# A change to a kernel

A Trainium2 kernel in raw Bass. Each change is traced through the code before it is run; then its result is given, and at the end why.

## The inputs

From the reference program:

~~~python
D_MODEL = 1024
BATCH = 1
SEQ = 512
DEPTH = 1
N_META = 16
BLOCK = 128
PAD = BLOCK - N_META
HEAD_DIM = 64
N_HEADS_A = 8
N_KV_A = 2
GROUP_A = N_HEADS_A // N_KV_A
WINDOW = 128
N_HEADS_B = 8
T5_BUCKETS = 32
T5_MAX_DIST = 128
PEER_HEADS = 8
PEER_NKEYS = 128
PEER_EXPERTS = PEER_NKEYS * PEER_NKEYS
PEER_DQ = 256
PEER_TOPK = 16
PEER_CHUNK = 128
LN_EPS = 1e-5
NEG = -1e30
DEEPNORM_ALPHA = (2 * DEPTH) ** 0.25
DEEPNORM_BETA = (8 * DEPTH) ** -0.25
FORGET_BIAS = 3.0
W_QA = N_HEADS_A * HEAD_DIM
W_KA = N_KV_A * HEAD_DIM
W_B = N_HEADS_B * HEAD_DIM
IN_SIZES = (W_QA, W_KA, W_KA, W_B, W_B, W_B, N_HEADS_B, D_MODEL, D_MODEL)
IN_VALUE_COLS = (False, False, True, False, False, True, False, False, False)
IN_COLS = W_QA + 2 * W_KA + 3 * W_B + N_HEADS_B + 2 * D_MODEL
kernel_name = 'hybrid_swa_fox_peer_block'
_drawn_inputs = setup_inputs
def setup_inputs(seed: int = 0) -> dict:
    key = jax.random.key(seed)
    ks = jax.random.split(key, 24)
    f32 = jnp.float32
    D = D_MODEL
    beta = DEEPNORM_BETA
    nrm = lambda k, shape, s: jax.random.normal(k, shape, f32) * s
    x = nrm(ks[0], (BATCH, SEQ, D), 1.0)
    meta_tokens = nrm(ks[1], (N_META, D), 1.0)
    emb_ln_g = 1.0 + nrm(ks[2], (D,), 0.02)
    emb_ln_b = nrm(ks[3], (D,), 0.02)
    rel_bias = nrm(ks[4], (T5_BUCKETS, N_HEADS_A), 0.5)
    in_keys = jax.random.split(ks[5], len(IN_SIZES))
    w_in = jnp.concatenate(
        [nrm(kk, (DEPTH, D, n), D ** -0.5 * (beta if isv else 1.0))
         for kk, n, isv in zip(in_keys, IN_SIZES, IN_VALUE_COLS)], axis=-1)
    b_in = nrm(ks[6], (DEPTH, IN_COLS), 0.02)
    f0 = W_QA + 2 * W_KA + 3 * W_B
    b_in = b_in.at[:, f0:f0 + N_HEADS_B].add(FORGET_BIAS)
    attn_sinks = nrm(ks[7], (DEPTH, N_HEADS_A), 0.5)
    w_pa = nrm(ks[8], (DEPTH, W_QA, D), W_QA ** -0.5 * beta)
    w_pb = nrm(ks[9], (DEPTH, W_B, D), W_B ** -0.5 * beta)
    w_o = nrm(ks[10], (DEPTH, D, D), D ** -0.5 * beta)
    ln1_g = 1.0 + nrm(ks[11], (DEPTH, D), 0.02)
    ln1_b = nrm(ks[12], (DEPTH, D), 0.02)
    peer_wq = nrm(ks[13], (DEPTH, D, PEER_HEADS * PEER_DQ), D ** -0.5)
    peer_subkeys = nrm(ks[14], (DEPTH, PEER_HEADS, 2, PEER_NKEYS, PEER_DQ // 2), (PEER_DQ // 2) ** -0.5)
    peer_u = nrm(ks[15], (DEPTH, PEER_EXPERTS, D), D ** -0.5 * beta)
    peer_v = nrm(ks[16], (DEPTH, PEER_EXPERTS, D), beta)
    ln2_g = 1.0 + nrm(ks[17], (DEPTH, D), 0.02)
    ln2_b = nrm(ks[18], (DEPTH, D), 0.02)
    return {'x': x, 'meta_tokens': meta_tokens, 'emb_ln_g': emb_ln_g, 'emb_ln_b': emb_ln_b,
            'rel_bias': rel_bias, 'w_in': w_in, 'b_in': b_in, 'attn_sinks': attn_sinks,
            'w_pa': w_pa, 'w_pb': w_pb, 'w_o': w_o, 'ln1_g': ln1_g, 'ln1_b': ln1_b,
            'peer_wq': peer_wq, 'peer_subkeys': peer_subkeys, 'peer_u': peer_u, 'peer_v': peer_v,
            'ln2_g': ln2_g, 'ln2_b': ln2_b}
def setup_inputs(seed=0):
    import zlib
    import numpy as np
    out = dict(_drawn_inputs(seed))
    spreads = {}
    factors = {'meta_tokens': 21.143,
     'rel_bias': 3.852,
     'attn_sinks': 64.0,
     'ln2_g': 8.243,
     'ln2_b': 8.334}
    for name, (base, spread) in spreads.items():
        noise = np.random.default_rng([zlib.crc32(name.encode()), seed]).standard_normal(out[name].shape)
        drawn = base * np.exp(spread * noise) if base else spread * noise
        out[name] = __import__('jax').numpy.asarray(drawn.astype(out[name].dtype))
    for name, factor in factors.items():
        out[name] = (out[name] * factor).astype(out[name].dtype)
    return out
~~~

## The kernel

This version passes the check below. Parts that the changes do not touch are left out, as marked.

~~~python
from contextlib import ExitStack
import numpy as np
import concourse.bass as bass
from concourse import mybir
P = 128
D = 1024
SEQ = 512
META = 16
COLS = SEQ + META
HALF = COLS // 2
KT = D // P
NBLK = SEQ // P
HEADS = 8
HD = 64
NKEYS = 128
TOPK = 16
# ... lines 17 to 22 left out
RING = 4
N_PROJ = 19
# ... lines 25 to 28 left out
FIRST_MERGE = N_PROJ
N_GATE = 2 * (KT - 1)
# ... lines 31 to 35 left out
UNITS = 2 * NBLK * HEADS
# ... lines 37 to 41 left out
CHUNK = 8
BATCHES = DENSE // CHUNK
STORED = 16
STORES = DENSE // STORED
STORE_PARTS = 4
VGROUP = 8
GATHERS = 7
SLOTS = HEADS * TOPK
# ... lines 50 to 58 left out
SEARCHES = sorted([(FIRST_PQ + 4 + 2 * h, FIRST_PQ + 5 + 2 * h, 0, h) for h in range(HEADS)] +
# ... lines 60 to 73 left out
COEF = 16
def items_per_step():
    vector = [1.16] * (2 * NKEYS)
    for first, second in zip(UNIT_FIRST, UNIT_SECOND):
# ... lines 78 to 81 left out
    for at in DECODE:
# ... lines 83 to 85 left out
    for at in BATCH_AT:
        vector[at] += 2.55 if at > TURN[-1] else 1.85
        tensor[at + 3] += 0.95
    for s in range(NKEYS - AHEAD, 2 * NKEYS - AHEAD):
        vector[s] += 1.02
    for at in TURN[1:]:
        vector[at + 1] += 0.7
    share = 0.98
    while True:
        counts, room = [0] * (2 * NKEYS), 0.0
        for s in range(9, 2 * NKEYS - 4):
            room += share * tensor[s] - vector[s]
            most = 1 if NKEYS - 22 <= s < NKEYS + 6 else 2
            while room > 0 and counts[s] < most and sum(counts) < len(ITEMS):
                counts[s] += 1
                room -= 1.22 if ITEMS[sum(counts) - 1][0] == DOT else 1.29
            room = min(room, 1.2)
        if sum(counts) == len(ITEMS):
# ... lines 104 to 118 left out
class Chain:
    def __init__(self, eng, sem):
        self.eng, self.sem, self.n, self.past = eng, sem, 0, 0
    def mark(self, ins):
        ins.then_inc(self.sem, 1)
        self.n += 1
    def settle(self):
        self.eng.wait_ge(self.sem, self.n + self.past)
# ... lines 127 to 129 left out
    def link(self, ins):
        self.mark(ins)
        self.settle()
    def loop(self, i, each):
        self.start, self.each, self.past = self.n, each, i * each
    def end(self, times):
        assert self.n - self.start == self.each, (self.n - self.start, self.each)
        self.n = self.start + self.each * times
        self.past = 0
# ... lines 139 to 146 stand in the diff
        return [(0, META, None), (META, P, 0)] if n == 0 else [(0, P, n - 1), (P, P, n)]
    return [(0, META, None)] + [(META + P * b, P, b) for b in range(n + 1)]
def width_of(u):
    c, k, _ = pieces_of(u)[-1]
    return c + k
PAIRED = UNITS // 2
STEPS = [(u, u + 1) for u in range(0, PAIRED, 2)] + [(u,) for u in range(PAIRED, UNITS)]
N_STEPS = len(STEPS)
def placed(s):
    return [(u, i * width_of(u)) for i, u in enumerate(STEPS[s])]
def pieces_at(s):
    return [(u, first + c, keys, b) for u, first in placed(s) for c, keys, b in pieces_of(u)]
def has_meta(s):
    return sum(b is None for _, _, _, b in pieces_at(s))
TILES = [4] * 14 + [3] * 2 + [2] * 16 + [2, 2, 2, 2, 1, 1, 0, 0] + [0, 0, 0, 0, 2, 2, 2, 2]
def tiles_before(s):
    return sum(TILES[:s])
# ... lines 164 to 169 stand in the diff
          w_pq, subkeys, u_exp, v_exp, u_rows, norm_rows, out):
    ctx = ExitStack()
    with ctx:
        def sem(name):
            return ctx.enter_context(nc.semaphore(name))
        def place(stack, **specs):
            return [stack.enter_context(nc.sbuf_tensor(n, s, t)) for n, (s, t) in specs.items()]
        cst, ncol, bcol = place(ctx, cst=([P, C_COLS], F32), ncol=([P, 4 * KT], F32), bcol=([P, N_PROJ + 16], F32))
        raw, hi, lo = place(ctx, raw=([P, RING, D], F32), hi=([P, RING, D], F32R), lo=([P, RING, D], F32R))
        with ExitStack() as s:
            tok, gain_shift = place(s, tok=([P, NBLK, D], F32), gain_shift=([P, 2, D], F32))
        hT_hi, hT_lo = place(ctx, hT_hi=([P, KT, COLS], F32R), hT_lo=([P, KT, COLS], F32R))
# ... lines 182 to 186 left out
        one = cst[:, C_ONE:C_ONE + 1]
        spare, = place(ctx, spare=([P, 1], F32))
        with ExitStack() as s:
            biasA, qaT = place(s, biasA=([P, HEADS, 2 * P], F32), qaT=([P, 4, SEQ], F32))
        with ExitStack() as s:
            late_gates, = place(s, late_gates=([P, N_GATE // 2, SEQ], F32))
        acc, = place(ctx, acc=([P, KT, SEQ], F32))
        with ExitStack() as s:
            xin, xT = place(s, xin=([P, 5, D], F32), xT=([P, 2, COLS], F32))
            stats, mv, rs = place(s, stats=([P, 5, 12], F32), mv=([P, 5, 2], F32), rs=([P, 4, 5], F32))
        with ExitStack() as s:
            vT, logf = place(s, vT=([P, 5, COLS], F32), logf=([HEADS, 6, COLS], F32))
        with ExitStack() as s:
            oT_hi, oT_lo = place(s, oT_hi=([P, 2, 4, SEQ], F32R), oT_lo=([P, 2, 4, SEQ], F32R))
            with ExitStack() as t:
# ... lines 202 to 208 stand in the diff
                    relb, buck, wrow = place(v, relb=([BUCKETS, HEADS], F32), buck=([BUCKETS, 3 * P], F32),
                                             wrow=([HEADS, 2, 3 * P], F32))
                early_gates, = place(t, early_gates=([P, N_GATE // 2, SEQ], F32))
            gate, mix = place(s, gate=([P, 2, 2, SEQ], F32), mix=([P, 2, 2, SEQ], F32))
            m_hi, m_lo = place(s, m_hi=([P, KT, SEQ], F32R), m_lo=([P, KT, SEQ], F32R))
        with ExitStack() as s:
            diag, unit_h = place(s, diag=([P, 2 * NBLK, P], F32), unit_h=([P, 2, SEQ], F32))
            stats1, mv1, rs1 = place(s, stats1=([P, NBLK, 24], F32), mv1=([P, NBLK, 2], F32), rs1=([P, 5, NBLK], F32))
        with ExitStack() as s:
# ... lines 218 to 246 left out
            with ExitStack() as t:
                act_t, act_hi, act_lo = place(t, act_t=([P, RING, DENSE], F32), act_hi=([P, RING, DENSE], F32R),
                                              act_lo=([P, RING, DENSE], F32R))
                gate_even, _, gate_odd = place(t, gate_even=([P, STORES, VGROUP * STORED], F32),
# ... lines 251 to 255 left out
        psS = ctx.enter_context(nc.psum_tensor("psS", [P, 2, 2 * SEQ], F32))
        psT = ctx.enter_context(nc.psum_tensor("psT", [P, 2 * SEQ], F32))
        psO = ctx.enter_context(nc.psum_tensor("psO", [P, 2, SEQ], F32))
        banks = [psS[:, 0, 0:SEQ], psS[:, 0, SEQ:], psS[:, 1, 0:SEQ], psS[:, 1, SEQ:],
                 psT[:, 0:SEQ], psT[:, SEQ:], psO[:, 0, :], psO[:, 1, :]]
# ... lines 261 to 264 left out
        wide = [psS[:, 0, :], psS[:, 1, :], psT[:, :], psO[:, :, :].rearrange("p o q -> p (o q)")]
        w_dram = nc.dram_tensor("w_dram", [P, HEADS, 3 * P], F32).ap()
        c_dram = nc.dram_tensor("c_dram", [HEADS, COLS], F32).ap()
# ... lines 268 to 270 left out
        idx_dram = nc.dram_tensor("idx_dram", [EXTRA, SLOTS], U32).ap()
        g_dram = nc.dram_tensor("g_dram", [EXTRA, SLOTS], F32).ap()
        v_rows = v_exp.rearrange("b a d -> (b a) d")
        cst_in, bias_in, x_in, keys_in = sem("cst_in"), sem("bias_in"), [sem(f"x_in{t}") for t in range(5)], sem("keys_in")
        landed = [sem(f"landed{r}") for r in range(RING)]
        hi_done, lo_done, slab_used = sem("hi_done"), sem("lo_done"), sem("slab_used")
        std_done, norm_done, turned, xT_done, hT_hi_done, hT_lo_done = (
            sem("std_done"), sem("norm_done"), sem("turned"), sem("xT_done"), sem("hT_hi_done"), sem("hT_lo_done"))
        evacuated = sem("evacuated")
        z_done, soft_done, c_done, c_out, ck_in, c_turned = (
# ... lines 281 to 288 stand in the diff
        r_done, h_done = sem("r_done"), sem("h_done")
        r_turned, r_stats_done, var1_done, std1_done = sem("r_turned"), sem("r_stats_done"), sem("var1_done"), sem("std1_done")
        rs1_done, diag_done, shift_done, spread_done, unit_done = (
            sem("rs1_done"), sem("diag_done"), sem("shift_done"), sem("spread_done"), sem("unit_done"))
        ones_set = sem("ones_set")
        sk_hi_done, sk_done, pq_hi_done, pq_lo_done, sc_mm, sc_done = (
            sem("sk_hi_done"), sem("sk_done"), sem("pq_hi_done"), sem("pq_lo_done"), sem("sc_mm"), sem("sc_done"))
        gelu_done, now_used, decoded = sem("gelu_done"), sem("now_used"), sem("decoded")
        sc_out, now_in = [sem(f"sc_out{r}") for r in range(2)], [sem(f"now_in{r}") for r in range(2)]
        gelu_out = [sem(f"gelu_out{r}") for r in range(RING)]
        less_done, g_exp_done, g_done, idx_turned, gT_hi_done, idx_done = (
            sem("less_done"), sem("g_exp_done"), sem("g_done"), sem("idx_turned"), sem("gT_hi_done"), sem("idx_done"))
        hotAB_done, hot_done, hot_lo_done = sem("hotAB_done"), sem("hot_done"), sem("hot_lo_done")
        G_mm, G_act = sem("G_mm"), sem("G_act")
        more_out, more_idx_in, more_g_in = sem("more_out"), sem("more_idx_in"), sem("more_g_in")
        repeated = sem("repeated")
        gates_out = [sem(f"gates_out{r}") for r in range(2)]
        gel_in_s, gate_in_s = [sem(f"gel_in{r}") for r in range(RING)], [sem(f"gate_in{r}") for r in range(2)]
        act_done, ahi_done, alo_done = sem("act_done"), sem("ahi_done"), sem("alo_done")
        row_turned, row_done = sem("row_turned"), sem("row_done")
        gat_in, item_done, coef_done = [sem(f"gat_in{r}") for r in range(GATHERS)], sem("item_done"), sem("coef_done")
        v_mm, y_added = sem("v_mm"), sem("y_added")
        out_turned, tok_done, out_sent = sem("out_turned"), sem("tok_done"), sem("out_sent")
        rows_in, var2_done, std2_done = sem("rows_in"), sem("var2_done"), sem("std2_done")
        act_step, dve_step = sem("act_step"), sem("dve_step")
# ... lines 314 to 316 left out
        stores_of = [sum(staging(q) == r for q in range(STORES)) for r in range(2)]
        def slab_source(n):
            if n < FIRST_MERGE:
                return w_proj[n]
            if n < FIRST_OUT:
                return w_merge[n - FIRST_MERGE]
# ... lines 323 to 329 left out
        def load(sp, n):
            if n >= RING:
                sp.wait_ge(lo_done, n - RING + 1)
            sp.dma_start(raw[:, n % RING, :], slab_source(n)).then_inc(landed[n % RING], 16)
        def split_hi(act, n):
            act.wait_ge(landed[n % RING], 16 * (n // RING + 1))
            if n >= RING:
                act.wait_ge(slab_used, n - RING + 1)
            nc.scalar.activation(hi[:, n % RING, :], raw[:, n % RING, :], ACT.Copy).then_inc(hi_done, 1)
        def split_lo(dve, n):
            dve.wait_ge(hi_done, n + 1)
            nc.vector.tensor_tensor(lo[:, n % RING, :], raw[:, n % RING, :], hi[:, n % RING, :].bitcast(F32),
                                    ALU.subtract).then_inc(lo_done, 1)
# ... lines 343 to 350 left out
        def gate_bank(v):
            return psS[:, v % 2, SEQ:] if v < N_GATE - 1 else psO[:, 0, :]
        def gate_input(v):
            half = N_GATE // 2
            return early_gates[:, v, :] if v < half else late_gates[:, v - half, :]
        def exp_count(s):
            return sum(2 if unit_of(u)[0] else 1 for step in STEPS[:s + 1] for u in step)
# ... lines 358 to 360 left out
        def _(sp):
            for t in range(NBLK):
                sp.dma_start(xin[:, t, :], x[t * P:(t + 1) * P, :]).then_inc(x_in[t], 16)
            sp.dma_start(xin[0:META, NBLK, :], meta).then_inc(x_in[NBLK], 16)
            sp.dma_start(cst[:, :], consts).then_inc(cst_in, 16)
            sp.dma_start(ncol[:, :], norm_cols).then_inc(cst_in, 16)
            sp.dma_start(bcol[:, :], b_cols).then_inc(cst_in, 16)
            for n in range(RING):
                load(sp, n)
            sp.dma_start(relb[:, :], rel_bias).then_inc(bias_in, 16)
            sp.dma_start(buck[:, :], buckets).then_inc(bias_in, 16)
            sp.dma_start(wrow[:, 1, :], outside).then_inc(bias_in, 16)
            sp.dma_start(snk[:, 0, :], sinks.partition_broadcast(P)).then_inc(bias_in, 16)
            for n in range(RING, LAST):
                load(sp, n)
                for k in range(NBLK * HEADS):
                    if UNIT_FIRST[k] + 5 == n:
                        _, _, t, h = SEARCHES[k]
# ... lines 379 to 398 left out
                if v == 20:
                    sp.wait_ge(slab_used, FIRST_V)
# ... lines 401 to 407 left out
        def _(pool):
# ... lines 409 to 415 left out
            pool.dma_start(c_dram[:, 0:META], logf[:, 5, SEQ:COLS]).then_inc(c_out, 16)
            pool.dma_start(c_dram[:, META:COLS], logf[:, 5, 0:SEQ]).then_inc(c_out, 16)
# ... lines 418 to 437 left out
        def _(act):
# ... lines 439 to 443 left out
            for k in range(KT):
# ... lines 445 to 447 left out
                nc.scalar.activation(xT[:, k % 2, :], psS[:, k % 2, 0:COLS], ACT.Identity, scale=ncol[:, k:k + 1],
                                     bias=ncol[:, KT + k:KT + k + 1]).then_inc(xT_done, 1)
                act.wait_ge(xT_done, k + 1)
                nc.scalar.activation(hT_hi[:, k, :], xT[:, k % 2, :], ACT.Copy).then_inc(hT_hi_done, 1)
# ... lines 452 to 458 left out
            for b in range(NBLK + 1):
                act.wait_ge(v_turned, b + 1)
                if b < NBLK:
                    nc.scalar.activation(vN[:, b, :], psS[:, b % 2, 0:640], ACT.Copy).then_inc(v_ready, 1)
                else:
                    nc.scalar.activation(vM[:, :], psT[0:META, 0:640], ACT.Copy).then_inc(v_ready, 1)
            for s in range(N_STEPS + 4):
                if s < N_STEPS:
                    act.wait_ge(nmax_done, s + 1)
                    if s >= 2:
                        act.wait_ge(p_turned, s - 1)
                    for u, first in placed(s):
                        window, n, h, tile, half = unit_of(u)
                        if window:
                            nc.scalar.activation(sexp[:, u:u + 1], snk[:, 0, h:h + 1], ACT.Exp,
                                                 bias=nmax[:, u:u + 1]).then_inc(exp_done, 1)
                        cols = slice(first, first + width_of(u))
                        nc.scalar.activation(pexp[:, s % 2, cols], psS[:, s % 2, cols], ACT.Exp,
                                             bias=nmax[:, u:u + 1], accum_out=rsum[:, 0, u:u + 1]).then_inc(exp_done, 1)
                v = slab_ended(s - 1)
                if v is not None:
                    act.wait_ge(slab_used, FIRST_MERGE + v + 1)
                    tile = N_PROJ + 8 * (v % 2) + v // 2
                    nc.scalar.activation(gate_input(v), gate_bank(v), ACT.Identity,
# ... lines 483 to 496 stand in the diff
                w = block_ended(s - 3)
                if w is not None:
                    act.wait_ge(pv_mm, s - 2)
                    nc.scalar.activation(oT_hi[:, w // NBLK, :, (w % NBLK) * P:(w % NBLK + 1) * P],
                                         psO[:, w % 2, :].rearrange("p (t q) -> p t q", t=4),
                                         ACT.Copy).then_inc(o_hi_done, 1)
            for j in range(2):
                split_hi(act, FIRST_MERGE + N_GATE + j + AHEAD)
            for m in range(KT):
# ... lines 506 to 508 left out
                for j in range(2):
                    if m < KT - 1:
                        nc.scalar.activation(gate[:, m % 2, j, :], gate_input(2 * m + j), ACT.Sigmoid).then_inc(gate_done, 1)
                    else:
                        act.wait_ge(slab_used, FIRST_MERGE + N_GATE + j + 1)
                        nc.scalar.activation(gate[:, m % 2, j, :], psS[:, 1, j * SEQ:(j + 1) * SEQ], ACT.Sigmoid,
                                             bias=bcol[:, N_PROJ + 8 * j + m:N_PROJ + 8 * j + m + 1]).then_inc(gate_done, 1)
                act.wait_ge(mix_done, m + 1)
                nc.scalar.activation(m_hi[:, m, :], mix[:, m % 2, 0, :], ACT.Copy).then_inc(m_hi_done, 1)
# ... lines 518 to 522 left out
            for t in range(NBLK):
                nc.scalar.activation(diag[:, NBLK + t, :], ident, ACT.Copy, scale=rs1[:, 4, t:t + 1]).then_inc(shift_done, 1)
# ... lines 525 to 532 left out
            nc.scalar.activation(sk_hi[:, :, :], sk_raw[:, :, :], ACT.Copy).then_inc(sk_hi_done, 1)
            for q in range(N_PQ + 1):
                if q < N_PQ:
                    n = FIRST_PQ + q
                    split_hi(act, n + AHEAD)
                    act.wait_ge(slab_used, n + 1)
                    if q >= 2:
                        act.wait_ge(sc_mm, q - 1)
                    nc.scalar.activation(pq_hi[:, q % 2, :], pq_bank(q), ACT.Copy).then_inc(pq_hi_done, 1)
                if q >= 1:
# ... lines 543 to 545 left out
                    nc.scalar.activation(sc[:, (q - 1) % 2, :], banks[4 + (q - 1) % 4], ACT.Copy).then_inc(sc_done, 1)
# ... lines 547 to 549 left out
            def rows_of_first_block():
# ... lines 551 to 553 left out
                nc.scalar.activation(y_row[:, :], wide[2], ACT.Copy, scale=ALPHA).then_inc(row_done, 1)
# ... lines 555 to 570 left out
            def hot_low_parts(b):
                r, at = b % 2, b * CHUNK % P
# ... lines 573 to 588 left out
            def gelu_of_dots(c):
                act.wait_ge(item_done, DOTS_DONE[COEF * (c + 1) - 1])
                cols = slice(COEF * c, COEF * (c + 1))
                nc.scalar.activation(coef[:, cols], dots[:, cols], ACT.Gelu).then_inc(coef_done, 1)
            def norm_of_row_std(cols):
                nc.scalar.activation(rs2[:, 0, cols], mv2[:, cols, 1], ACT.Sqrt, bias=eps).then_inc(std2_done, 1)
            split_hi(act, FIRST_U + AHEAD)
            act.wait_ge(h_done, KT)
            nc.scalar.activation(y_more[:, :].rearrange("p (k t s) -> p k t s", k=KT, s=PARTS),
                                 acc[:, :, SEQ - EXTRA:SEQ].unsqueeze(3).to_broadcast([P, KT, EXTRA, PARTS]),
                                 ACT.Copy).then_inc(repeated, 1)
            evacuated_batches = stored_parts = gelu_chunks = 0
            for s in range(2 * NKEYS):
                v = s - NKEYS
                if v + AHEAD >= 0 and v + AHEAD < NKEYS:
                    w = v + AHEAD
                    act.wait_ge(act_done, w + 1)
                    if w >= RING:
                        act.wait_ge(slab_used, FIRST_V + w - RING + 1)
                    nc.scalar.activation(act_hi[:, w % RING, :], act_t[:, w % RING, :], ACT.Copy).then_inc(ahi_done, 1)
                if s < NKEYS:
                    act.wait_ge(slab_used, FIRST_U + s + 1)
# ... lines 611 to 622 left out
                if s in TURN:
                    act.wait_ge(idx_turned, TURN.index(s))
                    nc.scalar.activation(gT_hi[:, :], banks[5][:, 0:P], ACT.Copy, scale=GATE_SCALE).then_inc(gT_hi_done, 1)
# ... lines 626 to 646 left out
        def _(dve):
# ... lines 648 to 655 left out
            for t in range(NBLK + 1):
                rows = P if t < NBLK else META
# ... lines 658 to 669 left out
            for t in range(NBLK + 1):
                rows = P if t < NBLK else META
# ... lines 672 to 681 left out
            for n in range(N_PROJ):
                split_lo(dve, n + AHEAD)
                dve.wait_ge(slab_used, n + 1)
# ... lines 685 to 695 left out
                if 1 <= n <= 4 or 7 <= n <= 10:
                    dst = (qaT[:, n - 1, :] if n <= 4 else qbT[:, n - 7, :])
                    V.tensor_scalar(dst, square, bias, HD ** -0.5, ALU.add, ALU.mult).then_inc(evacuated, 1)
                else:
                    dst = kaT[:, :] if n == 5 else vT[:, 0, :] if n == 6 else (
# ... lines 701 to 706 left out
                    else:
                        V.tensor_scalar(halves(dst), ps, bias, None, ALU.add).then_inc(evacuated, 1)
                if n == 3:
# ... lines 710 to 715 left out
                    V.tensor_tensor_scan(logf[:, 5, 0:SEQ], logf[:, 1, 0:SEQ], logf[:, 4, 0:SEQ],
                                         logf[:, 5, COLS - 1:COLS], ALU.mult, ALU.add).then_inc(c_done, 1)
                if n == N_EARLY + 2:
                    dve.wait_ge(bias_in, 64)
                    dve.wait_ge(w_mm, 1)
                    V.tensor_tensor(wrow[:, 0, :], psO[0:HEADS, 0, 0:3 * P], wrow[:, 1, :], ALU.add).then_inc(w_done, 1)
# ... lines 722 to 727 left out
            for s in range(N_STEPS + 5):
                last_step = 1 <= s <= N_STEPS
                if last_step:
                    u0, u1 = STEPS[s - 1][0], STEPS[s - 1][-1] + 1
                def sum_done():
                    if last_step:
                        dve.wait_ge(exp_done, exp_count(s - 1))
# ... lines 735 to 740 left out
                if s < N_STEPS:
                    u, count = STEPS[s][0], len(STEPS[s])
                    window, n, h, tile, half = unit_of(u)
                    L = width_of(u)
                    S = psS[:, s % 2, 0:count * L].rearrange("p (g k) -> p g k", g=count)
                    dve.wait_ge(s_mm, s + 1)
                    if window:
# ... lines 748 to 753 left out
                        V.tensor_tensor(nmax[:, u:u + count], nmax[:, u:u + count], snk[:, 1, h:h + count],
                                        ALU.min).then_inc(nmax_done, 1)
                    else:
# ... lines 757 to 765 left out
                        V.tensor_reduce(nmax[:, u:u + count], S, AX.X, ALU.max, negate=True).then_inc(nmax_done, 1)
# ... lines 767 to 771 left out
                if last_step:
# ... lines 773 to 775 left out
                    ins.then_inc(p_done, 1)
# ... lines 777 to 780 left out
                if w is not None:
                    dve.wait_ge(o_hi_done, w + 1)
                    cols = slice((w % NBLK) * P, (w % NBLK + 1) * P)
                    V.tensor_tensor(oT_lo[:, w // NBLK, :, cols], psO[:, w % 2, :].rearrange("p (t q) -> p t q", t=4),
                                    oT_hi[:, w // NBLK, :, cols].bitcast(F32), ALU.subtract).then_inc(o_lo_done, 1)
            for j in range(2):
                split_lo(dve, FIRST_MERGE + N_GATE + j + AHEAD)
            for m in range(KT):
                split_lo(dve, FIRST_MIX + m + AHEAD)
                dve.wait_ge(slab_used, FIRST_MIX + m + 1)
# ... lines 791 to 808 left out
            for m in range(KT):
# ... lines 810 to 814 left out
                dve.wait_ge(slab_used, FIRST_OUT + m + 1)
# ... lines 816 to 843 left out
            def top_first(k):
                _, _, t, h = SEARCHES[k]
                r = k % 2
                cols = slice(h * TOPK, (h + 1) * TOPK)
                first, second = slice(h * TOPK, h * TOPK + 8), slice(h * TOPK + 8, (h + 1) * TOPK)
# ... lines 849 to 874 left out
            def top_second(k):
                _, _, t, h = SEARCHES[k]
                first, second = slice(h * TOPK, h * TOPK + 8), slice(h * TOPK + 8, (h + 1) * TOPK)
# ... lines 878 to 930 left out
            def gate_weights(t):
# ... lines 932 to 935 left out
                dst = g_row[:, 0:SLOTS] if t == 0 else best[:, t % 2, :]
# ... lines 937 to 958 left out
            def hot(b):
# ... lines 960 to 962 left out
                first = b * CHUNK % P
# ... lines 964 to 975 left out
            def weights_of_dots(c):
# ... lines 977 to 979 left out
                cols = slice(COEF * c, COEF * (c + 1))
                own.mark(V.tensor_tensor(coef[:, cols], coef[:, cols], g_row[:, cols], ALU.mult))
            def item(i):
# ... lines 983 to 999 left out
                if j > 0:
                    dve.wait_ge(item_done, max(a + 1 for a, it in enumerate(ITEMS) if it == (AXPY, j - 1)))
# ... lines 1002 to 1022 left out
            for s in range(2 * NKEYS):
# ... lines 1024 to 1026 left out
                if 0 <= v + AHEAD < NKEYS:
# ... lines 1028 to 1038 left out
                    at = w % VGROUP * STORED
                    V.tensor_tensor(act_t[:, w % RING, :].rearrange("p (q t) -> p q t", t=STORED),
                                    gel_in[:, w % RING, :].rearrange("p (q t) -> p q t", t=STORED),
                                    gate_in[g % 2][:, :, at:at + STORED], ALU.mult).then_inc(act_done, 1)
                if 0 <= v + 2 < NKEYS:
                    w = v + 2
                    dve.wait_ge(ahi_done, w + 1)
                    if w >= RING:
                        dve.wait_ge(slab_used, FIRST_V + w - RING + 1)
# ... lines 1048 to 1070 left out
            def row_var(cols):
                own.settle()
                V.tensor_copy(rs2[:, 1, cols], mv2[:, cols, 1]).then_inc(var2_done, 1)
# ... lines 1074 to 1115 left out
        def _(pe):
            mm, turn = nc.tensor.matmul, nc.tensor.transpose
            def slab(n, slot, out_ap, x_h, x_l, ks, ends=(True, True)):
                for a, (k, kx) in enumerate(ks):
                    wh, wl = slab_parts(slot, k)
                    last = split_product(out_ap, wh, wl, x_h(kx), x_l(kx), ends[0] and a == 0,
                                         ends[1] and a == len(ks) - 1)
                return last
            def tokens(k):
                return hT_hi[:, k, 0:SEQ]
            def tokens_lo(k):
# ... lines 1127 to 1129 left out
            for k in range(KT + 1):
                if k < KT:
# ... lines 1132 to 1139 left out
                    turn(psS[:, k % 2, SEQ:COLS], xin[0:META, NBLK, k * P:(k + 1) * P],
                         ident[0:META, 0:META]).then_inc(turned, 1)
                if k >= 1:
                    j = k - 1
                    if j == 0:
                        pe.wait_ge(lo_done, N_EARLY)
                    pe.wait_ge(hT_lo_done, k)
                    for n in range(N_EARLY):
                        halves = [slice(0, HALF), slice(HALF, COLS)] if n == 0 else [slice(0, SEQ)]
                        for b, cols in enumerate(halves):
                            out_ap = banks[4 + b][:, 0:HALF] if n == 0 else banks[5 + n]
                            last = slab(n, n, out_ap, lambda k: hT_hi[:, k, cols], lambda k: hT_lo[:, k, cols],
                                        [(j, j)], ends=(j == 0, j == KT - 1))
                        if j == KT - 1:
                            last.then_inc(slab_used, 1)
            pe.wait_ge(xT_done, KT)
            for n in range(N_EARLY, N_PROJ):
                pe.wait_ge(lo_done, n + 1)
                if n >= N_EARLY + 2:
                    pe.wait_ge(evacuated, n - 1)
                if n == N_EARLY + 2:
                    pe.wait_ge(bias_in, 64)
                    mm(psO[0:HEADS, 0, 0:3 * P], relb[:, :], buck[:, :], start=True, stop=True).then_inc(w_mm, 1)
                if 1 <= n <= 4 or 7 <= n <= 10:
                    last = slab(n, n % RING, psS[:, n % 2, 0:SEQ], tokens, tokens_lo, all_k)
                else:
                    for b in range(2):
                        half = slice(b * HALF, (b + 1) * HALF)
                        last = slab(n, n % RING, psS[:, n % 2, b * SEQ:b * SEQ + HALF], lambda k: hT_hi[:, k, half],
                                    lambda k: hT_lo[:, k, half], all_k)
                last.then_inc(slab_used, 1)
                if n == 6:
                    pe.wait_ge(c_done, 1)
                    for b in range(NBLK):
                        last = turn(psO[:, 1, b * HEADS:(b + 1) * HEADS], logf[:, 5, b * P:(b + 1) * P],
# ... lines 1175 to 1177 left out
            for b in range(NBLK + 1):
                if 2 <= b < NBLK:
                    pe.wait_ge(v_ready, b - 1)
                for f in range(5):
                    if b < NBLK:
                        last = turn(psS[:, b % 2, f * P:(f + 1) * P], vT[:, f, b * P:(b + 1) * P], ident)
                    else:
                        last = turn(psT[0:META, f * P:(f + 1) * P], vT[:, f, SEQ:COLS], ident)
                last.then_inc(v_turned, 1)
            pe.wait_ge(v_ready, NBLK + 1)
            def key_runs(u):
                runs = []
                for c, width, b in pieces_of(u):
                    k = 0 if b is None else META + b * P
                    if runs and runs[-1][2] == k:
                        runs[-1] = (*runs[-1][:2], k + width)
                    else:
                        runs.append((c, k, k + width))
                c, k0, k1 = runs[-1]
# ... lines 1197 to 1230 stand in the diff
                        pe.wait_ge(pT_done, s - 1)
                        pe.wait_ge(pM_done, max(1, meta_count(s - 2)))
                    at = at_meta = 0
                    for _, c, width, b in pieces_at(s - 1):
                        src = pexp[:, (s - 1) % 2, c:c + width]
                        if b is None:
                            last = turn(psT[0:META, SEQ + at_meta:SEQ + at_meta + P], src, ident)
                            at_meta += P
                        else:
                            last = turn(psT[:, at:at + P], src, ident)
                            at += P
                    last.then_inc(p_turned, 1)
# ... lines 1243 to 1267 stand in the diff
                slab(n, n % RING, psS[:, 1, j * SEQ:(j + 1) * SEQ], tokens, tokens_lo, all_k).then_inc(slab_used, 1)
            pe.wait_ge(o_lo_done, 2 * NBLK)
            for m in range(KT):
                n = FIRST_MIX + m
                pe.wait_ge(lo_done, n + 1)
                if m == 1:
                    pe.wait_ge(gate_in_done, N_GATE)
                if m >= 2:
                    pe.wait_ge(mix_done, m - 1)
                for e in range(2):
                    last = slab(n, n % RING, banks[4 + 2 * (m % 2) + e], lambda k: oT_hi[:, e, k, :],
                                lambda k: oT_lo[:, e, k, :], [(4 * e + k, k) for k in range(4)])
                last.then_inc(slab_used, 1)
            pe.wait_ge(ones_set, 1)
            def turn_sum(k):
# ... lines 1283 to 1285 left out
                for t in range(NBLK):
                    at = (t % 2 * 2 + k % 2) * P
                    last = turn(sum_bank(k // 2, t)[:, at:at + P], acc[:, k, t * P:(t + 1) * P], ident)
# ... lines 1289 to 1291 left out
            for m in range(N_OUT):
                n = FIRST_OUT + m
                pe.wait_ge(lo_done, n + 1)
                if m >= 2:
                    pe.wait_ge(r_done, m - 1)
                for k in range(KT):
                    if m == 0:
                        pe.wait_ge(m_lo_done, k + 1)
                    last = slab(n, n % RING, psS[:, m % 2, 0:SEQ], lambda k: m_hi[:, k, :], lambda k: m_lo[:, k, :],
                                [(k, k)], ends=(k == 0, k == KT - 1))
                last.then_inc(slab_used, 1)
# ... lines 1303 to 1305 left out
            for part, (done, bank) in enumerate(((diag_done, 1), (shift_done, 3))):
                pe.wait_ge(done, NBLK)
                for t in range(NBLK):
                    last = mm(banks[bank][:, t * P:(t + 1) * P], ones[:, :], diag[:, part * NBLK + t, :],
                              start=True, stop=True)
                last.then_inc(spread_done, 1)
            for q in range(3):
                pe.wait_ge(lo_done, FIRST_PQ + q + 1)
            for k in range(KT):
                pe.wait_ge(hT_lo_done, KT + k + 1)
                for q in range(3):
                    n = FIRST_PQ + q
                    last = slab(n, n % RING, pq_bank(q), tokens, tokens_lo, [(k, k)], ends=(k == 0, k == KT - 1))
                    if k == KT - 1:
                        last.then_inc(slab_used, 1)
            for q in range(3, N_PQ + 1):
                if q < N_PQ:
                    n = FIRST_PQ + q
                    pe.wait_ge(lo_done, n + 1)
                    if q >= 4:
                        pe.wait_ge(pq_lo_done, q - 1 if q >= 6 else q - 3)
                    slab(n, n % RING, pq_bank(q), tokens, tokens_lo, all_k).then_inc(slab_used, 1)
# ... lines 1328 to 1341 left out
            def gate_matrices(b):
# ... lines 1343 to 1347 left out
                for c in range(CHUNK):
                    dst = banks[4 + 2 * r + c // 4][:, (c % 4) * P:(c % 4 + 1) * P]
# ... lines 1350 to 1363 left out
            for s in range(NKEYS):
                n = FIRST_U + s
                pe.wait_ge(lo_done, n + 1)
                if s >= RING:
                    pe.wait_ge(gelu_done, s - RING + 1)
                slab(n, n % RING, banks[s % RING][:, 0:DENSE], dense, dense_lo, all_k).then_inc(slab_used, 1)
# ... lines 1370 to 1397 left out
            for v in range(NKEYS - 2):
                pe.wait_ge(lo_done, FIRST_V + v + 1)
# ... lines 1400 to 1402 left out
                last.then_inc(slab_used, 1)
            pe.wait_ge(lo_done, LAST)
# ... lines 1405 to 1440 left out
def kernel(x, meta_tokens, emb_ln_g, emb_ln_b, rel_bias, w_in, b_in, attn_sinks, w_pa, w_pb, w_o,
# ... lines 1442 to 1444 left out
    a = {k: np.asarray(v) for k, v in dict(
        x=x, meta=meta_tokens, eg=emb_ln_g, eb=emb_ln_b, rel=rel_bias, w_in=w_in, b_in=b_in, sinks=attn_sinks, w_pa=w_pa,
        w_pb=w_pb, w_o=w_o, g1=ln1_g, b1=ln1_b, wq=peer_wq, sk=peer_subkeys, u=peer_u, v=peer_v, g2=ln2_g,
        b2=ln2_b).items()}
    order = [h + 4 * s for h in range(4) for s in range(2)]
# ... lines 1450 to 1454 left out
    pick = np.concatenate([np.arange(fb, fb + P)] + [np.arange(qa + h * HD, qa + (h + 1) * HD) for h in order] +
                          [np.arange(ka, ka + 2 * P), np.arange(qb, fb)])
    w_proj = tiles(win[:, pick])
    both = np.stack([tiles(win[:, ga:ga + D]), tiles(win[:, gb:gb + D]),
                     np.concatenate([tiles(a["w_pa"][0].reshape(HEADS, HD, D)[order].reshape(512, D)),
                                     tiles(a["w_pb"][0])], axis=2)], axis=1)
    w_merge = np.concatenate([both[:, :2].reshape(2 * KT, P, D), both[:, 2].reshape(KT, P, D)])
    bias = a["b_in"][0]
    b_cols = np.concatenate([bias[pick], bias[ga:ga + 2 * D]]).reshape(-1, P).T
    norm_cols = np.stack([a[n].reshape(KT, P) for n in ("eg", "eb", "g1", "b1")]).reshape(-1, P).T
# ... lines 1465 to 1471 stand in the diff
        "u_exp": a["u"][0].reshape(NKEYS, NKEYS, KT, P).transpose(1, 3, 2, 0).reshape(NKEYS, P, D),
        "v_exp": a["v"][0].reshape(NKEYS, NKEYS, D).transpose(1, 0, 2),
        "u_rows": a["u"][0].reshape(NKEYS, NKEYS, D).transpose(1, 0, 2).reshape(NKEYS * NKEYS, D),
        "norm_rows": np.stack([a["g2"][0], a["b2"][0]]),
    }
    nc = bacc.Bacc("TRN2", target_bir_lowering=False, num_devices=1)
    arrays, args = {}, []
    for name, v in ins.items():
        v = np.ascontiguousarray(v)
        arrays[f"in_{name}"] = v
# ... lines 1482 to 1486 left out
~~~

## The check

Each version is built for the chip and then run in the instruction-level simulator with its race detector on. The run must end, and the outputs must be finite and agree with the reference within bounds. A version can fail by a data race, a semaphore race, a deadlock, NaN or inf, wrong values, a read of memory that it has not written, or a refusal by the build. The simulator fills memory that was never written with NaN and refuses most reads of bytes that still belong to an earlier tile. The race detector takes semaphore waits and drains, with what follows from them, as order. Queue order serves between TensorE's matmuls and transposes, except in the row-tile case below; on another engine it does not order a compute instruction's write after an earlier compute instruction's read, whatever the distance. It also counts as data races, when nothing orders them, two engines on one PSUM bank and 32-partition quadrant, reads included; two matmuls from different row tiles of one tiling mode into one bank and quadrant; and two Pool instructions in which different Q7 cores both read or both write the same 16 partitions, the cores being counted from each operand's start partition. A wait on an engine's compute instruction covers its earlier compute instructions. Most reads of SBUF or PSUM bytes last written under another tensor's name are refused, padding included.

## Change 1, to the kernel above

~~~diff
--- before.py
+++ after.py
@@ -139,8 +139,7 @@
 def unit_of(u):
     window = u < UNITS // 2
     n, h = (u % (UNITS // 2)) // HEADS, u % HEADS
-    tile, half = (h % 4, h // 4) if window else (h // 2, h % 2)
-    return window, n, h, tile, half
+    return window, n, h, h // 2, h % 2
 def pieces_of(u):
     window, n, _, _, _ = unit_of(u)
     if window:
@@ -164,6 +163,10 @@
 def slab_ended(s):
     done, before = tiles_before(s + 1) // KT, tiles_before(s) // KT
     return done - 1 if 0 <= s < N_STEPS and done > before else None
+def paired_step(s):
+    return len(STEPS[s]) == 1
+def meta_slot(s, i):
+    return (s // 2 % 2, s % 2) if paired_step(s) else (s % 2, i)
 def block_ended(s):
     return STEPS[s][-1] // HEADS if 0 <= s < N_STEPS and STEPS[s][-1] % HEADS == HEADS - 1 else None
 def build(nc, x, meta, consts, buckets, outside, norm_cols, b_cols, rel_bias, sinks, w_proj, w_merge, w_out,
@@ -202,7 +205,7 @@
                 kaT, qbT, kbT = place(t, kaT=([P, COLS], F32), qbT=([P, 4, SEQ], F32), kbT=([P, 4, COLS], F32))
                 vN, vM = place(t, vN=([P, NBLK, 640], F32), vM=([META, 640], F32))
                 ckB, cq = place(t, ckB=([P, HEADS, COLS], F32), cq=([P, NBLK, HEADS], F32))
-                pexp, pT, pM = place(t, pexp=([P, 2, COLS], F32), pT=([P, 2, SEQ], F32), pM=([META, 2, 2, P], F32))
+                pexp, pT, pM = place(t, pexp=([P, 2, COLS], F32), pT=([P, 3, SEQ], F32), pM=([META, 2, 2, P], F32))
                 nmax, rsum, sexp, snk = place(t, nmax=([P, UNITS], F32), rsum=([P, 2, UNITS], F32),
                                               sexp=([P, UNITS], F32), snk=([P, 2, HEADS], F32))
                 with ExitStack() as v:
@@ -281,8 +284,8 @@
             sem("z_done"), sem("soft_done"), sem("c_done"), sem("c_out"), sem("ck_in"), sem("c_turned"))
         w_mm, w_done, w_stored, biasA_in = sem("w_mm"), sem("w_done"), sem("w_stored"), sem("biasA_in")
         v_turned, v_ready = sem("v_turned"), sem("v_ready")
-        s_mm, nmax_done, exp_done, p_done, p_turned, pT_done, pM_done = (
-            sem("s_mm"), sem("nmax_done"), sem("exp_done"), sem("p_done"), sem("p_turned"), sem("pT_done"), sem("pM_done"))
+        s_mm, head_mm, nmax_done, exp_done, p_done, p_turned, pT_done, pM_done = (
+            sem("s_mm"), sem("head_mm"), sem("nmax_done"), sem("exp_done"), sem("p_done"), sem("p_turned"), sem("pT_done"), sem("pM_done"))
         pv_mm, o_hi_done, o_lo_done = sem("pv_mm"), sem("o_hi_done"), sem("o_lo_done")
         gate_in_done = sem("gate_in_done")
         gate_done, mix_done, m_hi_done, m_lo_done = sem("gate_done"), sem("mix_done"), sem("m_hi_done"), sem("m_lo_done")
@@ -483,14 +486,16 @@
                                          bias=bcol[:, tile:tile + 1]).then_inc(gate_in_done, 1)
                 if 1 <= s <= N_STEPS:
                     act.wait_ge(p_turned, s)
-                    if s >= 3:
-                        act.wait_ge(pv_mm, s - 2)
+                    if s >= 4:
+                        act.wait_ge(pv_mm, s - 3)
                     cols = P * sum(b is not None for _, _, _, b in pieces_at(s - 1))
-                    nc.scalar.activation(pT[:, (s - 1) % 2, 0:cols], psT[:, 0:cols], ACT.Copy).then_inc(pT_done, 1)
+                    nc.scalar.activation(pT[:, (s - 1) % 3, 0:cols], psT[:, 0:cols], ACT.Copy).then_inc(pT_done, 1)
                     if has_meta(s - 1):
-                        cols = P * has_meta(s - 1)
-                        nc.scalar.activation(pM[:, (s - 1) % 2, :, :].rearrange("p g q -> p (g q)")[:, 0:cols],
-                                             psT[0:META, SEQ:SEQ + cols], ACT.Copy).then_inc(pM_done, 1)
+                        metas = has_meta(s - 1)
+                        slot, at = meta_slot(s - 1, 0)
+                        nc.scalar.activation(pM[:, slot, at:at + metas, :],
+                                             psT[0:META, SEQ:SEQ + P * metas].rearrange("p (g q) -> p g q", q=P),
+                                             ACT.Copy).then_inc(pM_done, 1)
                 v = slab_ended(s)
                 if v is not None:
                     split_hi(act, FIRST_MERGE + v + AHEAD)
@@ -1197,34 +1202,91 @@
                 if c + k1 - k0 > SEQ:
                     runs[-1:] = [(c, k0, k0 + SEQ - c), (SEQ, k0 + SEQ - c, k1)]
                 return runs
+            def score_pieces(u):
+                pieces = []
+                for c, k0, k1 in key_runs(u):
+                    parts = 2 if k1 - k0 >= 2 * P and not unit_of(u)[0] else 1
+                    each = (k1 - k0) // parts
+                    pieces += [(c + i * each, k0 + i * each, k0 + (i + 1) * each) for i in range(parts)]
+                return pieces
+            def score(r, u, first, piece):
+                window, n, h, tile, half = unit_of(u)
+                rows = slice(HD * half, HD * half + HD)
+                q = (qaT if window else qbT)[rows, tile, n * P:(n + 1) * P]
+                c, k0, k1 = piece
+                k = kaT[rows, k0:k1] if window else kbT[rows, tile, k0:k1]
+                return mm(psS[:, r % 2, first + c:first + c + k1 - k0], q, k, start=True, stop=True)
+            def scores_of_pair(r):
+                pe.wait_ge(exp_done, exp_count(r - 1))
+                units = [STEPS[r][0], STEPS[r + 1][0]]
+                if width_of(units[0]) > SEQ:
+                    pe.wait_ge(gate_in_done, N_GATE - 1)
+                pieces = score_pieces(units[0])
+                for a, piece in enumerate(pieces):
+                    for i, u in enumerate(units):
+                        last = score(r + i, u, 0, piece)
+                        if a == len(pieces) - 1:
+                            last.then_inc(s_mm, 1)
+            def gate_tile(done):
+                v, k = done // KT, done % KT
+                if k == 0:
+                    pe.wait_ge(lo_done, FIRST_MERGE + v + 1)
+                    if v >= 2:
+                        pe.wait_ge(gate_in_done, v - 1)
+                    if v == N_GATE - 1:
+                        pe.wait_ge(o_hi_done, 2 * NBLK - 1)
+                        pe.wait_ge(o_lo_done, 2 * NBLK - 1)
+                last = slab(FIRST_MERGE + v, (FIRST_MERGE + v) % RING, gate_bank(v), tokens, tokens_lo,
+                            [(k, k)], ends=(k == 0, k == KT - 1))
+                if k == KT - 1:
+                    last.then_inc(slab_used, 1)
+            def values_of(parts):
+                pieces = pieces_of(parts[0][0])
+                blocks = [0] * len(parts)
+                for a, (_, _, b) in enumerate(pieces):
+                    ends = dict(start=a == 0, stop=a == len(pieces) - 1)
+                    for i, (u, s, first, at_meta) in enumerate(parts):
+                        window, n, h, tile, half = unit_of(u)
+                        w = u // HEADS
+                        if w >= 2 and h == 0 and a == 0:
+                            pe.wait_ge(o_hi_done, w - 1)
+                            pe.wait_ge(o_lo_done, w - 1)
+                        f = half * HD if window else P + h * HD
+                        dst = psO[HD * half:HD * half + HD, w % 2, tile * P:(tile + 1) * P]
+                        if b is None:
+                            slot, at = meta_slot(s, at_meta)
+                            last = mm(dst, vM[:, f:f + HD], pM[:, slot, at, :], **ends)
+                        else:
+                            at = first + blocks[i] * P
+                            last = mm(dst, vN[:, b, f:f + HD], pT[:, s % 3, at:at + P], **ends)
+                            blocks[i] += 1
+                        if a == len(pieces) - 1 and (not window or i == 1):
+                            last.then_inc(pv_mm, 1)
             for s in range(-1, N_STEPS + 2):
                 r = s + 1
-                if r < N_STEPS:
+                tiles_now = range(tiles_before(max(s, 0)), tiles_before(s + 1))
+                if r < N_STEPS and paired_step(r):
+                    if r % 2 == 0:
+                        scores_of_pair(r)
+                    for done in tiles_now:
+                        gate_tile(done)
+                elif r < N_STEPS:
                     if r >= 2:
                         pe.wait_ge(exp_done, exp_count(r - 2))
-                    for u, first in placed(r):
-                        window, n, h, tile, half = unit_of(u)
-                        rows = slice(HD * half, HD * half + HD)
-                        if width_of(u) > SEQ:
-                            pe.wait_ge(gate_in_done, N_GATE - 1 - r % 2)
-                        q = (qaT if window else qbT)[rows, tile, n * P:(n + 1) * P]
-                        for c, k0, k1 in key_runs(u):
-                            k = kaT[rows, k0:k1] if window else kbT[rows, tile, k0:k1]
-                            last = mm(psS[:, r % 2, first + c:first + c + k1 - k0], q, k, start=True, stop=True)
-                    last.then_inc(s_mm, 1)
-                for done in range(tiles_before(max(s, 0)), tiles_before(s + 1)):
-                    v, k = done // KT, done % KT
-                    if k == 0:
-                        pe.wait_ge(lo_done, FIRST_MERGE + v + 1)
-                        if v >= 2:
-                            pe.wait_ge(gate_in_done, v - 1)
-                        if v == N_GATE - 1:
-                            pe.wait_ge(o_hi_done, 2 * NBLK - 1)
-                            pe.wait_ge(o_lo_done, 2 * NBLK - 1)
-                    last = slab(FIRST_MERGE + v, (FIRST_MERGE + v) % RING, gate_bank(v), tokens, tokens_lo,
-                                [(k, k)], ends=(k == 0, k == KT - 1))
-                    if k == KT - 1:
-                        last.then_inc(slab_used, 1)
+                    (u0, first0), (u1, first1) = placed(r)
+                    piece, = score_pieces(u0)
+                    last = score(r, u0, first0, piece)
+                    if len(tiles_now) == 0:
+                        last.then_inc(head_mm, 1)
+                        pe.wait_ge(head_mm, 1)
+                    for done in tiles_now[:1]:
+                        gate_tile(done)
+                    score(r, u1, first1, piece).then_inc(s_mm, 1)
+                    for done in tiles_now[1:]:
+                        gate_tile(done)
+                else:
+                    for done in tiles_now:
+                        gate_tile(done)
                 if 1 <= s <= N_STEPS:
                     pe.wait_ge(p_done, s)
                     if s >= 2:
@@ -1243,25 +1305,12 @@
                 if s >= 2:
                     pe.wait_ge(pT_done, s - 1)
                     pe.wait_ge(pM_done, max(1, meta_count(s - 2)))
-                    at = at_meta = 0
-                    for u in STEPS[s - 2]:
-                        window, n, h, tile, half = unit_of(u)
-                        w = u // HEADS
-                        if w >= 2 and h == 0:
-                            pe.wait_ge(o_hi_done, w - 1)
-                            pe.wait_ge(o_lo_done, w - 1)
-                        f = half * HD if window else P + h * HD
-                        dst = psO[HD * half:HD * half + HD, w % 2, tile * P:(tile + 1) * P]
-                        pieces = pieces_of(u)
-                        for a, (_, _, b) in enumerate(pieces):
-                            ends = dict(start=a == 0, stop=a == len(pieces) - 1)
-                            if b is None:
-                                last = mm(dst, vM[:, f:f + HD], pM[:, s % 2, at_meta, :], **ends)
-                                at_meta += 1
-                            else:
-                                last = mm(dst, vN[:, b, f:f + HD], pT[:, s % 2, at:at + P], **ends)
-                                at += P
-                    last.then_inc(pv_mm, 1)
+                    if not paired_step(s - 2):
+                        u0, u1 = STEPS[s - 2]
+                        second = P * sum(b is not None for _, _, b in pieces_of(u0))
+                        values_of([(u0, s - 2, 0, 0), (u1, s - 2, second, 1)])
+                    elif s % 2 == 1:
+                        values_of([(STEPS[s - 3][0], s - 3, 0, 0), (STEPS[s - 2][0], s - 2, 0, 0)])
             for j in range(2):
                 n = FIRST_MERGE + N_GATE + j
                 pe.wait_ge(lo_done, n + 1)
@@ -1465,7 +1514,7 @@
     cst, hot, outside = constants()
     ins = {
         "x": a["x"][0], "meta": a["meta"], "consts": cst, "buckets": hot, "outside": outside, "norm_cols": norm_cols,
-        "b_cols": b_cols, "rel_bias": a["rel"], "sinks": a["sinks"][0],
+        "b_cols": b_cols, "rel_bias": a["rel"][:, order], "sinks": a["sinks"][0][order],
         "w_proj": w_proj.reshape(N_PROJ, P, D), "w_merge": w_merge,
         "w_out": tiles(a["w_o"][0]).reshape(N_OUT, P, D), "w_pq": tiles(a["wq"][0]).reshape(N_PQ, P, D),
         "subkeys": a["sk"][0].reshape(2 * HEADS, NKEYS, P).transpose(2, 0, 1),
~~~

### Trace

1. Hunks in order.
- `unit_of`: window units take `tile, half = h // 2, h % 2` in place of `h % 4, h // 4`.
- New `paired_step` (true for single-unit steps, s >= 16) and `meta_slot`.
- `pT` grows from 2 to 3 slots, 2 KiB more per partition.
- New semaphore `head_mm`.
- ScalarE: the `pv_mm` wait becomes `s - 3` from s = 4; `pT` slot `% 3`; `pM` slot from `meta_slot`.
- TensorE scores: `score_pieces`, `score`, `scores_of_pair`, `gate_tile`, `values_of`; window steps issue score u0, one gate tile, score u1.
- TensorE values: interleaved over two units, paired steps only at odd s.
- Host: `rel_bias` and `sinks` permuted by `order`.

2. Sizes. UNITS = 64, PAIRED = 32, N_STEPS = 16 + 32 = 48; TILES has 14 + 2 + 16 + 8 + 8 = 48 entries summing to 56 + 6 + 32 + 10 + 8 = 112 = N_GATE * KT. The SBUF total cannot be formed from the printed lines, and the growth is small.

3. Head mapping. `order` = [0,4,1,5,2,6,3,7]. Old head h sat at tile h % 4, half h // 4. New slot h' sits at tile h' // 2, half h' % 2, which holds head order[h']. `sinks` and `rel_bias` are permuted alike, and `f = half * HD` picks the matching KV head. `w_pa` already follows `order` by tile and half. The mapping agrees.

4. Do the two window scores collide in PSUM? A window step now has u0 on rows 0:64 and u1 on rows 64:128, different row tiles, both with K = 64. Widths are 144 (n = 0) or 256, so u0 writes psS[:, r % 2, 0:256] and u1 256:512: one bank, all four quadrants. What separates them?
- s = -1, r = 0: `tiles_now` = range(0, 0), so `head_mm` is incremented by score u0 and waited at 1 before u1. Ordered by semaphore.
- s = 0..14, r = 1..15: TILES[s] is 4 or 3, so `head_mm` is used once only. Between the scores stands `gate_tile(done)`, a full 128-row product into `gate_bank(v)`, and no wait on u0.
The check grants queue order between TensorE instructions except across row tiles of one tiling mode in one bank and quadrant. The full-row matmul shares rows with both scores, so u0 to gate tile and gate tile to u1 are each ordered by the queue. The Trainium skill, "TensorE: Matmul & The Clock Gate", states that matmuls start and end in program order and overlap only through distinct row groups. The chain closes the conflict if the detector follows queue order through the middle matmul; this remains the doubtful spot.

5. Paired scores. `scores_of_pair(r)` alternates rows 0:64 into psS slot 0 and rows 64:128 into slot 1: different banks. For n = 3, width 528, runs split at SEQ: (0, 0, 512) halves into 256 + 256, plus (512, 512, 528). n = 1: 272 splits into 136 + 136; n = 2: 400 into 200 + 200. No piece crosses a bank. The wait `exp_done >= exp_count(r - 1)` covers the exps of steps r - 2 and r - 1, which read both slots. Columns 512:528 lie in the gate bank; `gate_in_done >= 13` covers v = 0..12. Tile 104 ends v = 12 at step 37 (tiles_before(38) = 94 + 10 = 104), before r = 40 at s = 39. `s_mm` gets one increment per step, in order r, r + 1.

6. Can the new exp wait deadlock? At r = 16 (s = 15) TensorE needs the exp of step 15. ScalarE iteration 15 needs `nmax_done >= 16` (s_mm 16, issued at s = 14) and `p_turned >= 14` (s = 14). ScalarE iteration 14 needs `p_turned >= 14` and `pv_mm >= 11`, given by values of step 10 at s = 12. VectorE iteration 14 needs exps of step 13. For r = 46 (s = 45): iteration 44 needs `p_turned >= 44` and `pv_mm >= 41`; TensorE s = 43 ran steps 40 and 41, reaching 42. Every printed wait is met earlier.

7. `pv_mm` counts. Window steps increment once (`i == 1`); paired values increment once per unit, at each unit's last piece. So count k + 1 means step k done, total 48. At s = 17, s - 2 = 15 is a window step; s = 18 does nothing; s = 19 does 16 and 17; s = 49 does 46 and 47.

8. `pT` ring. ScalarE iteration s writes slot (s - 1) % 3, last read by step s - 4; `pv_mm >= s - 3` says step s - 4 is done. For s = 20: step 16 is done at TensorE s = 19, which needs `pT_done >= 18`, from iteration 18. No cycle, and the overwrite is ordered.

9. `pM` slots, window steps. has_meta is 2 for n = 0 (steps 0..3), 0 for steps 4..15. `meta_slot(s - 1, 0)` = ((s - 1) % 2, 0), so the ring still has two slots.
- Iteration 1 writes slot 0 for step 0, iteration 2 slot 1 for step 1.
- Iteration 3 writes slot 0 for step 2. Slot 0 is read by `mm(dst, vM..., pM[:, slot, at, :])` of step 0, at TensorE s = 2. The `pv_mm` wait now starts at s >= 4, so iteration 3 has none. Its remaining wait is `act.wait_ge(p_turned, 3)`.
- In TensorE's loop the transposes of iteration s come before the values of that iteration, but `p_turned` reaches 3 in iteration s = 3, after the values of step 0 issued in s = 2. A wait on an engine's compute instruction covers its earlier compute instructions, so the read is covered.
- Iteration 4 writes slot 1 for step 3; step 1's values ran at s = 3, covered by `p_turned >= 4`.

10. `pM` slots, paired steps. Step t uses (t // 2 % 2, t % 2): 16 to (0,0), 17 to (0,1), 18 to (1,0), 19 to (1,1), 20 to (0,0). Iteration 21 overwrites step 16's slot after `pv_mm >= 18`. Reads follow `pM_done >= meta_count(s - 2)`, which covers s - 3 too.

11. Interleaved accumulation. Both units write psO bank w % 2, partitions 0:64 and 64:128, same columns. The Trainium skill, "PSUM — Partial Sum Buffer", states that a first matmul clears bits only on the quadrants it writes, so the two groups stay independent. Both use rows from partition 0 (vM 16 rows, vN 128 rows). Both units share n, so the pieces match; `second` is P or 2P as in the transposes.

12. psO reuse and oT copies. `act.wait_ge(pv_mm, s - 2)` for block_ended(s - 3): step 23 ends at TensorE s = 25, read at iteration 26. h == 0 waits on `o_hi_done`, `o_lo_done` >= w - 1 before both units' first matmuls. For v = 13 (s = 44) the wait `o_hi_done >= 7` needs block w = 6, step 39, done at s = 41, copied at iteration 42, which needs `p_turned >= 42`. Met.

13. Weighing. Mapping, counts, rings and waits close. The riskiest new access is score u1 into the bank of score u0 from another row tile for r = 1..15, closed only by `gate_tile(done)` between them, with `head_mm` for r = 0. If the detector does not chain through the full-row matmul, a data race is reported at r = 1. The forecast is a pass, with a data race as the main alternative.

Verdict before the run: it passes the check (chance of passing: 57 in 100).

### Result

The version failed with a data race.

~~~text
PsumBankConflict: PSUM bank conflict (core 0): PE WRITE(psS) and the earlier PE WRITE(psS) both use PSUM bank 2, partitions 0-31, and nothing orders them: the earlier instruction is PE instruction #793 and engine PE is only synchronized with PE instructions through #791. PSUM collision: two Tensor Engine matmuls from different row tiles (stationary operands at SBUF partitions 0 and 64, tiling mode 64x128) write the same PSUM bank quadrant (partitions 0-127 and 0-127) without ordering. The PE array runs different row tiles of one tiling mode concurrently; on trn2 this is NRT error 1004 (PSUM_COLLISION) at 4 or more fp32 columns per matmul and silently wrong sums at 1-2 columns.
Prior Instruction I-11523 :  PE Matmult out=[dt.float32@psS_set+1024:[[2048, 128], [1, 144]]] in=[dt.float32@kaT_set:[[528, 64], [1, 144]], dt.float32@qaT_set+512:[[2048, 64], [1, 128]]] start_tensor_calc=True stop_tensor_calc=True tile_size=(64, 128) tile_position=(0, 0) 
Current Instruction I-11528 :  PE Matmult out=[dt.float32@psS_set+1168:[[2048, 128], [1, 144]]] in=[dt.float32@kaT_set+33792:[[528, 64], [1, 144]], dt.float32@qaT_set+131584:[[2048, 64], [1, 128]]] start_tensor_calc=True stop_tensor_calc=True tile_size=(64, 128) tile_position=(64, 0)  update:S[s_mm]++1
~~~

## Trying a fix

Steps 4 and 13 of the trace located this. Offset 1024 is `psS` slot 1, so r = 1: #793 is score u0, tile (0, 0), and u1 sits at (64, 0), both 144 wide. The detector does not chain through `gate_tile(done)`. Every window step needs the `head_mm` wait that covers r = 0.

~~~diff
--- before.py
+++ after.py
@@ -1277,9 +1277,8 @@
                     piece, = score_pieces(u0)
                     last = score(r, u0, first0, piece)
-                    if len(tiles_now) == 0:
-                        last.then_inc(head_mm, 1)
-                        pe.wait_ge(head_mm, 1)
+                    last.then_inc(head_mm, 1)
                     for done in tiles_now[:1]:
                         gate_tile(done)
+                    pe.wait_ge(head_mm, r + 1)
                     score(r, u1, first1, piece).then_inc(s_mm, 1)
                     for done in tiles_now[1:]:
~~~

Each of the 16 window steps now raises `head_mm` once on score u0 and waits for r + 1 before score u1, the order that already let r = 0 through. The gate tile still stands between the two. No increment can come before the wait for the previous count, and score u0 does not depend on u1, so no deadlock arises there. Paired scores use separate banks. A later fault, hidden so far in the paired steps or in the value products, is the main risk. Chance of passing: 84 in 100.

The patched version passed the check.

The run confirms that a wait on `head_mm` at each of the 16 window steps orders score u1 after score u0, and that no second fault shows; the patched version was not run on a chip. The patch cures the fault. Score u1 may no longer start while u0 is unfinished, but paired steps and the order of issue keep the change's form. No other printed place needs the same mend.

## Why change 1 failed

The deciding rule comes from the check and the message: queue order does not serve between matmuls from different row tiles of one tiling mode into one PSUM bank and quadrant, and a matmul issued in between earns no exception. Only a wait or a drain, with what follows from it, orders the two writes.

In the kernel before the change both units of a window step had the same `half` (h // 4), hence one row tile, and queue order was enough. The new `h % 2` removed that protection, and the wait under `if len(tiles_now) == 0` gave it back at r = 0 alone.

The Trainium skill, "PSUM — Partial Sum Buffer", states that two writes from different row tiles of one tiling mode into one bank and quadrant collide on trn2. Whether the full-row gate matmuls between them would prevent the overlap on a chip was not run.

The trace in hindsight. Step 4 found the pair, the bank and the single use of `head_mm`, then rested on two links, "u0 to gate tile and gate tile to u1 are each ordered by the queue". What fails is the chain made of them: the step left open whether queue order carries through a full-row matmul, and the forecast assumed that it does. The printed check withholds queue order across row tiles of one tiling mode in one bank and quadrant. The wait that `gate_tile` makes at r = 1, on `lo_done`, does not follow from score u0 of that step, so r = 1 was a certain report; step 13 named the pair as the riskiest access, but its forecast of a pass was wrong. At r = 1 the columns are 0:144 and 144:288, not the 256-wide case that step 4 quoted. Step 4 also overstated its source with "overlap only through distinct row groups": that page ties the row-group condition to LDWEIGHTS overlapping matmuls in flight, and it also has one matmul's drain overlapping the next one's fill.

To carry over. When a change puts two matmuls from different row tiles of one tiling mode into one PSUM bank and quadrant, look on every loop trip for a wait or a drain before the second from which the first one's completion follows; other matmuls issued between them do not count as order for the check.
